# A change to a kernel

A Trainium2 kernel in raw Bass. Each change is traced through the code before it is run; then its result is given, and at the end why.

## The inputs

From the reference program:

~~~python
D_MODEL = 2048
BATCH = 1
SEQ = 256
DEPTH = 1
HEAD_DIM = 64
N_FOX_HEADS = 16
N_DIL_HEADS = 16
FOX_WIDTH = N_FOX_HEADS * HEAD_DIM
DIL_WIDTH = N_DIL_HEADS * HEAD_DIM
MIX_WIDTH = FOX_WIDTH + DIL_WIDTH
ROPE_THETA = 500000.0
ROPE_DIM = HEAD_DIM // 4
DILATED_PAIRS = ((128, 1), (512, 4), (2048, 16))
Q_BLOCK = 128
PEER_HEADS = 8
PEER_N_KEYS = 128
PEER_N_EXPERTS = PEER_N_KEYS * PEER_N_KEYS
PEER_KEY_DIM = 256
PEER_HALF = PEER_KEY_DIM // 2
PEER_TOPK = 16
PEER_TOKEN_BLOCK = 128
RMS_EPS = 1e-6
IN_COLS = 3 * FOX_WIDTH + N_FOX_HEADS + 3 * DIL_WIDTH
MIX_WIDTH_2 = D_MODEL
SWA_WIDTH = 3 * MIX_WIDTH_2 // 8
SWA_HEADS = SWA_WIDTH // HEAD_DIM
SWA_KV_HEADS = SWA_HEADS // 3
SWA_GROUP = SWA_HEADS // SWA_KV_HEADS
WINDOW = 128
SWA_BLOCK = 128
REL_BUCKETS = 32
REL_MAX_DIST = 128
GLA_WIDTH = 3 * MIX_WIDTH_2 // 8
GLA_HEADS = 4
GLA_DV = GLA_WIDTH // GLA_HEADS
GLA_DK = GLA_DV // 2
GLA_LOWRANK = 16
GLA_CHUNK = 64
GATE_NORMALIZER = 16.0
GATE_LOG_MIN = -1.0
def setup_inputs(seed=0):
    out = dict(first_inputs(seed))
    for name, value in second_inputs(seed + 1).items():
        if name != "x":
            out[name + "_2"] = value
    return out
def setup_inputs(seed=0):
    import zlib
    import numpy as np
    out = dict(_drawn_inputs(seed))
    spreads = {}
    factors = {'fox_out_gain': 4.153,
     'dil_out_gain': 3.711,
     'ffn_norm_gain': 22.267,
     'swa_sinks_2': 8.0,
     'gla_gate_b_2': 3.729,
     'gla_norm_2': 10.525,
     'sb_out_norm_2': 8.475,
     'swa_out_norm_2': 4.149,
     'norm_mlp_2': 2.997}
    for name, (base, spread) in spreads.items():
        noise = np.random.default_rng([zlib.crc32(name.encode()), seed]).standard_normal(out[name].shape)
        drawn = base * np.exp(spread * noise) if base else spread * noise
        out[name] = __import__('jax').numpy.asarray(drawn.astype(out[name].dtype))
    for name, factor in factors.items():
        out[name] = (out[name] * factor).astype(out[name].dtype)
    return out
~~~

## The kernel

This version passes the check below. Parts that the changes do not touch are left out, as marked.

~~~python
from contextlib import ExitStack
import numpy as np
import concourse.bass as bass
from concourse import mybir
ALU = mybir.AluOpType
ACT = mybir.ActivationFunctionType
F32 = mybir.dt.float32
F32R = mybir.dt.float32r
BF16 = mybir.dt.bfloat16
U32 = mybir.dt.uint32
AX = mybir.AxisListType.X
P = 128
S = 256
NT = S // P
D = 2048
KT = D // P
HD = 64
EPS = 1e-6
NEG = -1e30
SUB = 8
RING = 4
WIDE = 512
IN1 = 6160
FQ, FK, FV, FG, DQ, DK, DV = 0, 1024, 2048, 3072, 3088, 4112, 5136
FOX_H = DIL_H = 16
IN2 = 5136
AQ, AK, AV, BQ, BK, BV, BR, BL, CQ, CK, CV = 0, 768, 1024, 1280, 1664, 2048, 2816, 3584, 3600, 4112, 4624
SWA_H, SWA_G = 12, 3
GLA_H, GLA_K, GLA_V, GLA_R = 4, 96, 192, 16
SB_H = 8
PH, TOPK, NKEY = 8, 16, 128
HALF_J = 64
N1, NB1 = 440, 14
N2, NB2 = 428, 12
PEER_ROUNDS, MLP_ROUNDS = 8, 4
C_IDENT, C_IOTA = 0, 128
K_UTRI, K_ONES, K_SUF, K_GTRI, K_GBLK, K_COS, K_SIN, K_HALF, K_MASK, K_COUNT, K_STRICT = (
    0, 128, 256, 384, 512, 640, 656, 672, 674, 1058, 1442)
K_COLS = 1570
TW = 383
def fixed_constants():
    out = np.zeros((P, 256), np.float32)
    out[:, C_IDENT:C_IDENT + P] = np.eye(P)
    out[:, C_IOTA:C_IOTA + P] = np.arange(P)
    return out
# ... lines 46 to 83 left out
def build(nc, a, out):
    ctx = ExitStack()
    with ctx:
        def sb(name, shape, dt=F32, stack=ctx):
            return stack.enter_context(nc.sbuf_tensor(name, shape, dt))
        def sem(name):
            return ctx.enter_context(nc.semaphore(name))
        raw = sb("raw", [P, RING, 2 * WIDE])
        w_hi = sb("w_hi", [P, RING, 2 * WIDE], F32R)
        w_lo = sb("w_lo", [P, RING, 2 * WIDE], F32R)
        h = sb("h", [P, NT, D])
        fix = sb("fix", [P, 256])
        ident_b = sb("ident_b", [P, P], BF16)
        back = sb("back", [P, NT, WIDE])
        stats = sb("stats", [P, 4, 16])
        big = sb("big", [P, 18464])
        proj1 = big[:, 0:NT * IN1].rearrange("p (t n) -> p t n", t=NT)
        proj2 = big[:, 0:NT * IN2].rearrange("p (t n) -> p t n", t=NT)
        mix = big[:, 12320:16416].rearrange("p (t n) -> p t n", t=NT)
        gain = big[:, 16416:18464]
        last_gain = big[:, 0:D]
        pq = big[:, 0:4096].rearrange("p (t n) -> p t n", t=NT)
        pqT = big[:, 4096:8192].rearrange("p (g s) -> p g s", g=16)
        skT = big[:, 8192:10240].rearrange("p (g n) -> p g n", g=16)
        sc = big[:, 10240:14336].rearrange("p (t g n) -> p t g n", t=NT, g=16)
        cand = big[:, 14336:16384]
        top_v = big[:, 0:512].rearrange("p (t g k) -> p t g k", t=NT, g=16)
        top_i = big[:, 512:1024].rearrange("p (t g k) -> p t g k", t=NT, g=16)
        top_f = big[:, 1024:1536].rearrange("p (t g k) -> p t g k", t=NT, g=16)
        best_v = big[:, 1536:1792].rearrange("p (t g k) -> p t g k", t=NT, g=PH)
        best_c = big[:, 1792:2048].rearrange("p (t g k) -> p t g k", t=NT, g=PH)
        rank = big[:, 2048:2560].rearrange("p (s t n) -> p s t n", s=2, t=NT)
        ranku = big[:, 2560:2816]
        chosen = big[:, 2816:3584].rearrange("p (s t n) -> p s t n", s=3, t=NT)
        gsum = big[:, 3584:3616].rearrange("p (s n) -> p s n", s=2)
        scr = big[:, 3616:3872]
        chosenT = big[:, 16416:17184].rearrange("p (s n) -> p s n", s=3)
        gates = big[:, 0:S * HALF_J].rearrange("p (s j) -> p j s", j=HALF_J)
        gates_w = big[:, 0:S * HALF_J]
        hid = big[:, 17184:18208].rearrange("p (t n) -> p t n", t=NT)
        with ExitStack() as part:
            x_hi = sb("x_hi", [P, KT, S], F32R, part)
            x_lo = sb("x_lo", [P, KT, S], F32R, part)
            a_hi = sb("a_hi", [P, KT, S], F32R, part)
            a_lo = sb("a_lo", [P, KT, S], F32R, part)
        with ExitStack() as part:
            sb("beside", [P, 2 * KT * S], F32, part)
            one1 = sb("one1", [P, 4, 8, P], F32, part)
            is2 = sb("is2", [P, 4, 8, HALF_J], F32, part)
            one2 = sb("one2", [P, 4, 8, HALF_J], F32, part)
        with ExitStack() as part:
            qkT = sb("qkT", [HD, 2, 2 * S], F32, part)
            prob = sb("prob", [P, 2, 3 * P], F32, part)
            probT = sb("probT", [P, 2, 3 * P], F32, part)
            hs = sb("hs", [P, 4, 5, 2], F32, part)
            fg = sb("fg", [P, 4, 2, 16], F32, part)
            c8 = sb("c8", [16, S], F32, part)
            c_rest = sb("c_rest", [16, S], F32, part)
            c_mid = sb("c_mid", [16, S], BF16, part)
            c_parts = sb("c_parts", [80, 2, S], BF16, part)
            rope = sb("rope", [P, 4, 32, 8], F32, part)
            biased = sb("biased", [P, 2, 3 * P], F32, part)
            g_log = sb("g_log", [P, NT, 384], F32, part)
            g_tmp = sb("g_tmp", [P, 384], F32, part)
            q_dec = sb("q_dec", [P, NT, 384], F32, part)
            k_inv = sb("k_inv", [P, NT, 384], F32, part)
        with ExitStack() as part:
            sb("beside_x", [P, 2 * KT * S], F32, part)
            kc = sb("kc", [P, K_COLS], F32, part)
            mask_b = sb("mask_b", [P, 3 * P], BF16, part)
            fbias = sb("fbias", [P, 16], F32, part)
            sinks = sb("sinks", [P, SWA_H], F32, part)
            buck = sb("buck", [33, TW + 1], F32, part)
            rel = sb("rel", [33, SWA_H], F32, part)
            relrow = sb("relrow", [SWA_H, TW + 1], F32, part)
            gw = sb("gw", [33, 384], F32, part)
            blT = sb("blT", [33, S], F32, part)
            k_end = sb("k_end", [P, NT, 2, 384], F32, part)
            with ExitStack() as fox:
                pick = sb("pick", [80, FOX_H, S], BF16, fox)
            with ExitStack() as swa:
                bias_t = sb("bias_t", [P, SWA_H, S], F32, swa)
            g_dec = sb("g_dec", [GLA_K, 4], F32, part)
            qdT = sb("qdT", [GLA_K, 4, P], F32, part)
            state = sb("state", [GLA_K, 4, GLA_V], F32, part)
            g_sc = sb("g_sc", [P, P], F32, part)
            sbw = sb("sbw", [P, 4, 3 * P], F32, part)
        with ExitStack() as part:
            sb("beside_qk", [P, 1024], F32, part)
# ... lines 173 to 176 left out
        ps = ctx.enter_context(nc.psum_tensor("ps", [P, 8, 512], F32))
        ps_flat = ps[:].rearrange("p b n -> p (b n)")
        rel_rows = nc.dram_tensor("rel_rows", (SWA_H, P, TW + 1), F32, kind="Internal").ap()
        hid_rows = nc.dram_tensor("hid_rows", (4 * PEER_ROUNDS, P, NT * WIDE), F32, kind="Internal").ap()
        ident = fix[:, C_IDENT:C_IDENT + P]
        iota = fix[:, C_IOTA:C_IOTA + P]
        def KC(at, n=P):
            return kc[:, at:at + n]
# ... lines 185 to 205 left out
        ch_turned, ch_copied = sem("ch_turned"), sem("ch_copied")
        one1_made, is2_made, one2_made, g_summed, g_copied = sem("one1_made"), sem("is2_made"), sem("one2_made"), sem("g_summed"), sem("g_copied")
        bl_turned, bl_copied, gpre_made = sem("bl_turned"), sem("bl_copied"), sem("gpre_made")
        gla_abs, gla_soft, gla_log = sem("gla_abs"), sem("gla_soft"), sem("gla_log")
# ... lines 210 to 227 left out
        def after(name):
            b, x, y, nb = sections[name]
            kind = {"in1": (1, 0), "query": (1, 0), "in2": (1, 0), "out1": (0, 1), "out2": (0, 1)}.get(name, (.5, .5))
            return b + nb, x + int(nb * kind[0]), y + int(nb * kind[1])
        def bank(parity, t):
            return 2 * parity + t
        def over_blocks(eng, nb, block):
            block(0, 0)
            block(1, 1)
            if nb == 4:
                block(2, 0)
                block(3, 1)
            else:
                with eng.Fori(0, nb // 2 - 1) as i:
                    block(2 * i + 2, 0)
                    block(2 * i + 3, 1)
        GATES_AT = {0: 74, 1: 4}
        def batches_at(half, pos):
            return [m for m in range(32) if GATES_AT[half] + 3 * m // 2 == pos]
        def static(v):
            return isinstance(v, int)
# ... lines 249 to 255 left out
        def _(sp):
            def load(B, c, src):
                q = SUB * B + c
                if not static(q) or q >= RING:
                    sp.wait_ge(lo_made, q - RING + 1)
                n = src.shape[1] * src.shape[2]
                sp.dma_start(raw[:, c % RING, 0:n], src.rearrange("p k n -> p (k n)")).then_inc(raw_loaded[c % RING], 16)
            def gemm(name, w):
                b0, _, _, nb = sections[name]
                def blk(b, parity):
                    for c in range(SUB):
                        load(b0 + b, c, w[b, c])
                over_blocks(sp, nb, blk)
            def rounds(name, first_round, count, w_in, w_out):
                b0 = sections[name][0]
                def one(r):
                    for i in range(8):
                        for c in range(SUB):
                            w = w_in if i < 4 else w_out
                            load(b0 + 8 * r + i, c, w[4 * (first_round + r) + i % 4, c])
                one(0)
                with sp.Fori(1, count) as r:
                    one(r)
# ... lines 279 to 282 left out
            def phase(up, nd, nu):
                for i in range(4):
                    for c in range(SUB):
                        w = a["peer_up"][4 * nu + i, c] if up else a["peer_down"][4 * nd + i, c]
                        load(b0 + 4 * (nd + nu) + i, c, w)
# ... lines 288 to 297 left out
                phase(True, 8, r + 4)
            gemm("in2", a["w_in_2"])
            gemm("out2", a["w_out_2"])
            rounds("mlp", 0, MLP_ROUNDS, a["w_mlp_in_2"], a["w_mlp_out_2"])
            sp.wait_ge(normed, NT * len(norms))
            sp.dma_start(out[0].rearrange("(t p) d -> p t d", p=P), h[:]).then_inc(out_stored, 16)
            sp.wait_ge(out_stored, 16)
        @block.gpsimd
        def _(pool):
            steps = [0]
            def step(ins):
                steps[0] += 1
                ins.then_inc(pool_step, 1)
                pool.wait_ge(pool_step, steps[0])
            def spread(dst, row):
                return pool.dma_start(dst, row.partition_broadcast(P))
            pool.dma_start(fix[:], a["fix"]).then_inc(fix_loaded, 16)
            pool.dma_start(h[:], a["x"][0].rearrange("(t p) d -> p t d", p=P)).then_inc(x_loaded, 16)
            spread(gain, a["attn_norm_gain"][0]).then_inc(gain_loaded, 16)
            pool.dma_start(kc[:], a["kc"]).then_inc(kc_loaded, 16)
            spread(fbias[:], a["forget_bias"][0]).then_inc(small_loaded, 16)
            pool.wait_ge(fix_loaded, 16)
            nc.gpsimd.memset(pick[:], 0.0).then_inc(pick_made, 1)
            pool.wait_ge(pick_made, 1)
            for at in (0, 32, 64):
                nc.gpsimd.tensor_copy(pick[at:at + 16], fix[at:at + 16, C_IDENT + at:C_IDENT + at + 16].unsqueeze(2)
                                      .to_broadcast([16, FOX_H, S])).then_inc(pick_made, 1)
            pool.wait_ge(normed, NT * 1)
            spread(gain[:, 0:1024], a["fox_out_gain"][0]).then_inc(gain_loaded, 16)
            spread(gain[:, 1024:2048], a["dil_out_gain"][0]).then_inc(gain_loaded, 16)
            pool.wait_ge(normed, NT * 2)
            spread(gain, a["ffn_norm_gain"][0]).then_inc(gain_loaded, 16)
            pool.wait_ge(chunk_used, SUB * after("query")[0])
            pool.dma_start(skT, a["peer_sub_keys"]).then_inc(small_loaded, 16)
            for half in range(2):
                base = 32 * half
                def batch(n, slot, half=half, base=base):
                    pool.wait_ge(is2_made, base + n + 1)
                    at = bass.ds(8 * n, 8)
                    nc.gpsimd.tensor_tensor(
                        one2[:, slot], is2[:, slot],
                        chosenT[:, 2, at].unsqueeze(2).to_broadcast([P, 8, HALF_J]), ALU.mult).then_inc(one2_made, 1)
                with pool.Fori(0, 8) as i:
                    for slot in range(4):
                        batch(4 * i + slot, slot)
            pool.wait_ge(added_out, after("peer")[2])
            spread(gain, a["final_norm_gain"]).then_inc(gain_loaded, 16)
            pool.wait_ge(normed, NT * 4)
            spread(gain, a["norm_mix_2"][0]).then_inc(gain_loaded, 16)
            step(nc.gpsimd.memset(gw[:], 0.0))
            step(nc.gpsimd.memset(blT[:], 0.0))
            step(nc.gpsimd.memset(blT[32:33, :], 1.0))
            nc.gpsimd.memset(rel[32:33, :], 1.0).then_inc(rel_ready, 1)
            pool.dma_start(kc[:], a["kc"]).then_inc(kc_loaded, 16)
            pool.dma_start(rel[0:32, :], a["rel_bias_2"]).then_inc(small_loaded, 16)
            pool.dma_start(buck[:], a["buck"]).then_inc(small_loaded, 16)
            pool.dma_start(gw[0:GLA_R, :], a["gla_gate_w_2"][0]).then_inc(small_loaded, 16)
            pool.dma_start(gw[32:33, :], a["gla_gate_b_2"]).then_inc(small_loaded, 16)
            spread(sinks[:], a["swa_sinks_2"][0]).then_inc(small_loaded, 16)
            pool.wait_ge(row_copied, 1)
            for p in range(4):
                pool.dma_start(rel_rows[:, 32 * p:32 * p + 32, :],
                               relrow[:].unsqueeze(1).to_broadcast([SWA_H, 32, TW + 1])).then_inc(rows_stored, 16)
            pool.wait_ge(rows_stored, 64)
            sheared = rel_rows.rearrange("h q x -> h (q x)")[:, 127:127 + P * TW]
            sheared = sheared.rearrange("h (q x) -> q h x", x=TW)[:, :, 0:S]
            pool.dma_start(bias_t[:], sheared).then_inc(bias_loaded, 16)
            pool.wait_ge(normed, NT * 5)
            spread(gain[:, 0:768], a["swa_out_norm_2"][0]).then_inc(gain_loaded, 16)
            for i in range(GLA_H):
                spread(gain[:, 768 + GLA_V * i:768 + GLA_V * (i + 1)], a["gla_norm_2"][0]).then_inc(gain_loaded, 16)
            spread(gain[:, 1536:2048], a["sb_out_norm_2"][0]).then_inc(gain_loaded, 16)
            pool.wait_ge(normed, NT * 6)
            spread(gain, a["norm_mlp_2"][0]).then_inc(gain_loaded, 16)
            pool.wait_ge(normed, NT * 7)
            spread(last_gain, a["norm_final_2"]).then_inc(gain_loaded, 16)
        def split_hi(act, B, c, n):
            q = SUB * B + c
            act.wait_ge(raw_loaded[c % RING], 16 * (2 * B + c // RING + 1))
            if not static(q) or q >= RING:
                act.wait_ge(chunk_used, q - RING + 1)
            act.activation(w_hi[:, c % RING, 0:2 * n], raw[:, c % RING, 0:2 * n], ACT.Copy).then_inc(hi_made, 1)
        def split_lo(dve, B, c, n):
            q = SUB * B + c
            dve.wait_ge(hi_made, q + 1)
            nc.vector.tensor_tensor(w_lo[:, c % RING, 0:2 * n], raw[:, c % RING, 0:2 * n],
                                    w_hi[:, c % RING, 0:2 * n].bitcast(F32), ALU.subtract).then_inc(lo_made, 1)
        @block.scalar
        def _(act):
            steps = [0]
            def step(ins):
                steps[0] += 1
                ins.then_inc(act_step, 1)
                act.wait_ge(act_step, steps[0])
# ... lines 392 to 412 left out
            def turn_hi(k):
                for g in range(8):
                    act.wait_ge(x_turned, 8 * k + g + 1)
                    act.activation(x_hi[:, 2 * g:2 * g + 2, :].rearrange("p k s -> p (k s)"), ps[:, 4 + g % 2, :],
                                   ACT.Copy).then_inc(x_hi_made, 1)
            def drain(B, parity, n, dst):
                act.wait_ge(chunk_used, SUB * (B + 1))
                for t in range(NT):
                    last = act.activation(dst(t), ps[:, bank(parity, t), 0:n], ACT.Copy)
                last.then_inc(copied_out, 1)
            def gemm(name, n, dst):
                b0, _, _, nb = sections[name]
                def place(b):
                    return lambda t: dst[:, t, bass.ds(b * n, n)]
                def blk(b, parity):
                    for c in range(SUB):
                        if c == 3 and dst is not None and not (static(b) and b == 0):
                            drain(b0 + b - 1, 1 - parity, n, place(b - 1))
                        split_hi(act, b0 + b, c, n)
                over_blocks(act, nb, blk)
                if dst is not None:
                    drain(b0 + nb - 1, 1, n, place(nb - 1))
            def rounds(name, h0, count, func):
                b0 = sections[name][0]
                def one(r):
                    for i in range(8):
                        B = b0 + 8 * r + i
# ... lines 440 to 453 left out
                def split_hidden(r, i):
                    pair = ps[:, 4 + 2 * (i % 2):6 + 2 * (i % 2), :].rearrange("p b n -> p (b n)")
                    act.wait_ge(hid_turned, h0 + 4 * r + i + 1)
                    act.activation(pair, pair, ACT.Square).then_inc(hid_full, 1)
                    act.wait_ge(hid_full, h0 + 4 * r + i + 1)
                    act.activation(a_hi[:, 4 * i:4 * i + 4, :].rearrange("p k s -> p (k s)"), pair,
                                   ACT.Copy).then_inc(hid_hi, 1)
# ... lines 461 to 463 left out
            def copy_qk(i):
                act.wait_ge(qk_turned, i + 1)
                if i >= 2:
                    act.wait_ge(scored, i - 1)
                act.activation(qkT[:, i % 2, :], ps[0:HD, 6 + i % 2, :], ACT.Copy).then_inc(qk_copied, 1)
# ... lines 469 to 513 left out
            def spill(n):
                act.wait_ge(copied_out, c0 + n + 1)
                act.dma_start(hid_rows[n], hid.rearrange("p t n -> p (t n)")).then_inc(spilled, 16)
            def reload(n):
                act.wait_ge(spilled, 16 * (n + 1))
                if not static(n) or n > 0:
                    act.wait_ge(hid_turned, n)
                act.dma_start(back[:].rearrange("p t n -> p (t n)"), hid_rows[n]).then_inc(reloaded, 16)
            def split_gated(n, pair):
                act.wait_ge(hid_full, n + 1)
                act.activation(a_hi[:, 4 * pair[0]:4 * pair[0] + 4, :].rearrange("p k s -> p (k s)"),
                               ps[:, pair[1]:pair[1] + 2, :].rearrange("p b n -> p (b n)"), ACT.Copy).then_inc(hid_hi, 1)
            def copy_gates(half, n):
                act.wait_ge(g_summed, 32 * half + n + 1)
                act.activation(gates_w[:, 8 * HALF_J * n:8 * HALF_J * (n + 1)], ps[:, 6 + n % 2, :], ACT.Copy).then_inc(g_copied, 1)
            def phase(up, nd, nu, prev_up, fill_next, extra=None, more=True):
                for i in range(4):
# ... lines 531 to 563 left out
            def beside(base, half):
                def extra(pos):
# ... lines 566 to 571 left out
                    if half == 0 and pos == 71:
                        act.wait_ge(ch_turned, 3)
                        for s in range(3):
                            act.activation(chosenT[:, s, :], ps[:, 4 + s // 2, S * (s % 2):S * (s % 2) + S], ACT.Copy).then_inc(ch_copied, 1)
                    for n in batches_at(half, pos - 4):
                        copy_gates(half, n)
# ... lines 578 to 650 left out
        def _(dve):
            V = nc.vector
            steps = [0]
            def step(ins):
                steps[0] += 1
                ins.then_inc(dve_step, 1)
                dve.wait_ge(dve_step, steps[0])
# ... lines 658 to 680 left out
            def turn_lo(k):
                for g in range(8):
                    dve.wait_ge(x_hi_made, 8 * k + g + 1)
                    V.tensor_tensor(x_lo[:, 2 * g:2 * g + 2, :].rearrange("p k s -> p (k s)"), ps[:, 4 + g % 2, :],
                                    x_hi[:, 2 * g:2 * g + 2, :].rearrange("p k s -> p (k s)").bitcast(F32),
                                    ALU.subtract).then_inc(x_lo_made, 1)
            def add_block(B, parity, at):
                dve.wait_ge(chunk_used, SUB * (B + 1))
                for t in range(NT):
                    last = V.tensor_tensor(h[:, t, at * WIDE:(at + 1) * WIDE], ps[:, bank(parity, t), :],
                                           h[:, t, at * WIDE:(at + 1) * WIDE], ALU.add)
                last.then_inc(added_out, 1)
            def gemm(name, n, adds):
                b0, _, _, nb = sections[name]
                def blk(b, parity):
                    for c in range(SUB):
                        if c == 3 and adds and b > 0:
                            add_block(b0 + b - 1, 1 - parity, b - 1)
                        split_lo(dve, b0 + b, c, n)
                over_blocks(dve, nb, blk)
                if adds:
                    add_block(b0 + nb - 1, 1, nb - 1)
            def rounds(name, h0, count):
                b0 = sections[name][0]
                def rest(r, i):
                    dve.wait_ge(hid_hi, h0 + 4 * r + i + 1)
                    pair = ps[:, 4 + 2 * (i % 2):6 + 2 * (i % 2), :].rearrange("p b n -> p (b n)")
                    V.tensor_tensor(a_lo[:, 4 * i:4 * i + 4, :].rearrange("p k s -> p (k s)"), pair,
                                    a_hi[:, 4 * i:4 * i + 4, :].rearrange("p k s -> p (k s)").bitcast(F32),
                                    ALU.subtract).then_inc(hid_lo, 1)
                def one(r, first):
                    for i in range(8):
                        B = b0 + 8 * r + i
                        for c in range(SUB):
                            if c == 3 and (i >= 5 or (i == 0 and not first)):
                                add_block(B - 1, (i - 1) % 2, (i - 5) % 4 if i else 3)
                            split_lo(dve, B, c, WIDE)
                            if c == 4 and 2 <= i <= 4:
                                rest(r, i - 2)
                            if c == 7 and i == 4:
                                rest(r, 3)
# ... lines 722 to 725 left out
            def max_head(i):
                dve.wait_ge(scored, i + 1)
                if i >= 4:
                    dve.wait_ge(head_out, i - 3)
                s, src = hs[:, i % 4], ps[:, 4 + i % 2]
                V.reduce_max(s[:, 0, 0:1], src[:, 0:P], AX)
                step(V.reduce_max(s[:, 0, 1:2], src[:, P:3 * P], AX))
                V.tensor_scalar(s[:, 1, :], s[:, 0, :], -(HD ** -0.5), None, ALU.mult).then_inc(max_made, 1)
            def max_swa(i):
                j = i - FOX_H - DIL_H
                dve.wait_ge(scored, i + 1)
                dve.wait_ge(head_out, i - 3)
                s, src, dst = hs[:, i % 4], ps[:, 4 + i % 2], biased[:, i % 2]
                V.scalar_tensor_tensor(out=dst[:, 0:P], in0=src[:, 0:P], scalar=HD ** -0.5, in1=bias_t[:, j, P:2 * P],
                                       op0=ALU.mult, op1=ALU.add)
                step(V.scalar_tensor_tensor(out=dst[:, P:3 * P], in0=src[:, P:3 * P], scalar=HD ** -0.5,
                                            in1=bias_t[:, j, :], op0=ALU.mult, op1=ALU.add))
                V.reduce_max(s[:, 0, 0:1], dst[:, 0:P], AX)
                step(V.reduce_max(s[:, 0, 1:2], dst[:, P:3 * P], AX))
                V.tensor_scalar(s[:, 1, :], s[:, 0, :], sinks[:, j:j + 1], -1.0, ALU.max, ALU.mult).then_inc(max_made, 1)
            def count_head(i):
                dve.wait_ge(exp_made, i + 1)
                s = hs[:, i % 4]
                for n, (at, w) in enumerate(((0, P), (P, 2 * P))):
                    last = V.tensor_tensor_reduce(prob[:, i % 2, at:at + w], prob[:, i % 2, at:at + w],
                                                  KC(K_COUNT + at, w), 1.0, 0.0, ALU.mult, ALU.add, s[:, 2, n:n + 1])
                last.then_inc(counted, 1)
            def copy_p(i):
                dve.wait_ge(p_turned, i + 1)
                if i >= 2:
                    dve.wait_ge(pv_made, i - 1)
                V.tensor_copy(probT[:, i % 2, :], ps[:, i % 2, 0:3 * P]).then_inc(p_copied, 1)
            def out_head(i, at, sink=False):
                s = hs[:, i % 4]
                dve.wait_ge(pv_made, i + 1)
                if sink:
                    step(V.tensor_tensor(s[:, 2, :], s[:, 2, :], s[:, 4, :], ALU.add))
                step(V.reciprocal(s[:, 3, :], s[:, 2, :]))
                for t in range(NT):
                    last = V.tensor_scalar(mix[:, t, at:at + HD], ps[:, 2 + i % 2, HD * t:HD * t + HD],
                                           s[:, 3, t:t + 1], None, ALU.mult)
                last.then_inc(head_out, 1)
# ... lines 768 to 772 left out
            dve.wait_ge(small_loaded, 16)
            step(V.tensor_tensor(fg[:, 0], proj1[:, :, FG:FG + 16], fbias[:].unsqueeze(1).to_broadcast([P, NT, 16]), ALU.add))
            step(V.tensor_scalar(fg[:, 1], fg[:, 0], -1.0, None, ALU.mult))
            V.tensor_tensor(fg[:, 1], fg[:, 1], fg[:, 0], ALU.max).then_inc(gate_abs, 1)
            dve.wait_ge(gate_soft, 1)
            V.scalar_tensor_tensor(out=fg[:, 0], in0=fg[:, 0], scalar=0.0, in1=fg[:, 3], op0=ALU.min,
                                   op1=ALU.subtract).then_inc(gate_log, 1)
            step(V.memset(c_parts[:], 0.0))
            dve.wait_ge(kc_loaded, 16)
            V.tensor_copy(mask_b[:], KC(K_MASK, 3 * P)).then_inc(masks_made, 1)
            dve.wait_ge(cum_copied, 1)
            step(V.tensor_copy(c_parts[0:16, 0], c8[:]))
            step(V.tensor_tensor(c_rest[:], c8[:], c_parts[0:16, 0], ALU.subtract))
            step(V.tensor_copy(c_mid[:], c_rest[:]))
            V.tensor_copy(c_parts[32:48, 0], c_mid[:])
            step(V.tensor_tensor(c8[:], c_rest[:], c_mid[:], ALU.subtract))
            step(V.tensor_copy(c_parts[64:80, 0], c8[:]))
            V.tensor_scalar(c_parts[:, 1], c_parts[:, 0], -1.0, None, ALU.mult).then_inc(c_split, 1)
            for t in range(NT):
                qk = proj1[:, t, DQ:DQ + 2 * 1024].rearrange("p (n d) -> p n d", d=HD)
                x1, x2 = qk[:, :, 0:8], qk[:, :, 8:16]
                cos = KC(K_COS + 8 * t, 8).unsqueeze(1).to_broadcast([P, 32, 8])
                sin = KC(K_SIN + 8 * t, 8).unsqueeze(1).to_broadcast([P, 32, 8])
                V.tensor_tensor(rope[:, 0], x1, cos, ALU.mult)
                V.tensor_tensor(rope[:, 1], x2, sin, ALU.mult)
                V.tensor_tensor(rope[:, 2], x2, cos, ALU.mult)
                step(V.tensor_tensor(rope[:, 3], x1, sin, ALU.mult))
                V.tensor_tensor(x1, rope[:, 0], rope[:, 1], ALU.subtract)
                V.tensor_tensor(x2, rope[:, 2], rope[:, 3], ALU.add).then_inc(roped, 1)
                dve.wait_ge(roped, t + 1)
# ... lines 803 to 818 left out
            def best(v, i, vals, work):
                step(V.max(v[:, 0:8], vals))
                V.max_index(i[:, 0:8].bitcast(U32), v[:, 0:8], vals)
                step(V.match_replace(work, v[:, 0:8], vals, -3.0e38))
                step(V.max(v[:, 8:16], work))
                step(V.max_index(i[:, 8:16].bitcast(U32), v[:, 8:16], work))
            def best_keys(t, g):
                if g % 4 == 0:
                    dve.wait_ge(sc_copied, 4 * t + g // 4 + 1)
                best(top_v[:, t, g], top_i[:, t, g], sc[:, t, g, :], scr[:, 0:NKEY])
            def all_sums(t):
                sums = cand.rearrange("p (g a b) -> p g a b", g=PH, a=TOPK)
                for g in range(PH):
                    last = V.tensor_tensor(sums[:, g], top_v[:, t, 2 * g].unsqueeze(2).to_broadcast([P, TOPK, TOPK]),
                                           top_v[:, t, 2 * g + 1].unsqueeze(1).to_broadcast([P, TOPK, TOPK]), ALU.add)
                step(last)
            def best_pairs(t, g):
                best(best_v[:, t, g], best_c[:, t, g], cand[:, 256 * g:256 * g + 256], scr)
            bv = big[:, 1536:1792].rearrange("p (g k) -> p g k", k=TOPK)
            def ranks():
                step(V.tensor_copy(big[:, 1024:1536], big[:, 512:1024].bitcast(U32)))
                code = big[:, 1792:2048].bitcast(U32)
                step(V.tensor_scalar(ranku.bitcast(U32), code, 4, None, ALU.logical_shift_right))
                step(V.tensor_copy(big[:, 2048:2304], ranku.bitcast(U32)))
                step(V.tensor_scalar(ranku.bitcast(U32), code, 15, None, ALU.bitwise_and))
                step(V.tensor_copy(big[:, 2304:2560], ranku.bitcast(U32)))
                step(V.tensor_copy(gsum[:, 0, :].unsqueeze(2), bv[:, :, 0:1]))
                V.tensor_tensor(bv, bv, gsum[:, 0, :].unsqueeze(2).to_broadcast([P, 16, TOPK]), ALU.subtract).then_inc(gate_diff, 1)
            def look_up(s, t, part):
                hot = cand.rearrange("p (n k) -> p n k", k=TOPK)
                if part == 0:
                    step(V.tensor_tensor(hot, rank[:, s, t].unsqueeze(2).to_broadcast([P, P, TOPK]),
                                         iota[:, 0:TOPK].unsqueeze(1).to_broadcast([P, P, TOPK]), ALU.is_equal))
                if part == 1:
                    for g in range(PH):
                        hg = hot[:, TOPK * g:TOPK * g + TOPK, :]
                        last = V.tensor_tensor(hg, hg, top_f[:, t, 2 * g + s].unsqueeze(1).to_broadcast([P, TOPK, TOPK]), ALU.mult)
                    step(last)
                if part == 2:
                    step(V.tensor_reduce(chosen[:, s, t], hot, AX, ALU.add))
            def softmax_gates():
                dve.wait_ge(gate_exp, 1)
                step(V.tensor_reduce(gsum[:, 0, :], bv, AX, ALU.add))
                step(V.reciprocal(gsum[:, 1, :], gsum[:, 0, :]))
                V.tensor_tensor(chosen[:, 2].rearrange("p t (g k) -> p (t g) k", k=TOPK), bv,
                                gsum[:, 1, :].unsqueeze(2).to_broadcast([P, 16, TOPK]), ALU.mult).then_inc(chosen_made, 1)
            def search(pos):
                if pos < 32:
                    best_keys(pos // 16, pos % 16)
                elif pos < 50:
                    t, g = divmod(pos - 32, 9)
                    all_sums(t) if g == 0 else best_pairs(t, g - 1)
                elif pos == 50:
                    ranks()
                elif pos < 63:
                    n = pos - 51
                    look_up(n // 6, n // 3 % 2, n % 3)
                elif pos == 63:
                    softmax_gates()
            def batch(half, n):
                if half == 0 and n == 0:
                    dve.wait_ge(ch_copied, 3)
                if half == 1 and n == 0:
                    dve.wait_ge(chunk_used, SUB * (b0 + 40))
                if half or n >= 4:
                    dve.wait_ge(g_summed, 32 * half + n - 3)
                at = slice(8 * n, 8 * n + 8)
                V.tensor_tensor(one1[:, n % 4], iota.unsqueeze(1).to_broadcast([P, 8, P]),
                                chosenT[:, 0, at].unsqueeze(2).to_broadcast([P, 8, P]), ALU.is_equal).then_inc(one1_made, 1)
                V.tensor_tensor(is2[:, n % 4],
                                iota[:, HALF_J * half:HALF_J * half + HALF_J].unsqueeze(1).to_broadcast([P, 8, HALF_J]),
                                chosenT[:, 1, at].unsqueeze(2).to_broadcast([P, 8, HALF_J]), ALU.is_equal).then_inc(is2_made, 1)
            b0 = sections["peer"][0]
            def fill(n, g, local):
                dve.wait_ge(hid_turned, n + 1)
                pair = ps[:, 4 + 2 * (g % 2):6 + 2 * (g % 2), :].rearrange("p b (k s) -> p (b k) s", s=S)
                V.tensor_tensor(pair, pair, gates[:, bass.ds(16 * local + 4 * g, 4), :], ALU.mult).then_inc(hid_full, 1)
            def rest(n, g):
                dve.wait_ge(hid_hi, n + 1)
                pair = ps[:, 4 + 2 * (g % 2):6 + 2 * (g % 2), :].rearrange("p b n -> p (b n)")
                V.tensor_tensor(a_lo[:, 4 * g:4 * g + 4, :].rearrange("p k s -> p (k s)"), pair,
                                a_hi[:, 4 * g:4 * g + 4, :].rearrange("p k s -> p (k s)").bitcast(F32),
                                ALU.subtract).then_inc(hid_lo, 1)
            def phase(up, nd, nu, prev_up, fill_next, half, extra=None):
                for i in range(4):
                    B = b0 + 4 * (nd + nu) + i
                    for c in range(SUB):
                        if c == 3 and (prev_up if i == 0 else up):
                            add_block(B - 1, (i - 1) % 2, (i - 1) % 4)
                        split_lo(dve, B, c, WIDE)
                        if i == 3 and fill_next:
                            f = nu + 1 if up else nu
                            if c == 5:
                                fill(4 * f, 0, f - 4 * half)
                            if c == 6:
                                rest(4 * f, 0)
                            if c == 7:
                                fill(4 * f + 1, 1, f - 4 * half)
                        if i == 0 and up:
                            if c == 0:
                                rest(4 * nu + 1, 1)
                            if c == 1:
                                fill(4 * nu + 2, 2, nu - 4 * half)
                            if c == 2:
                                rest(4 * nu + 2, 2)
                            if c == 3:
                                fill(4 * nu + 3, 3, nu - 4 * half)
                            if c == 4:
                                rest(4 * nu + 3, 3)
                        if extra:
                            extra(SUB * i + c)
            def beside(base, half):
                def extra(pos):
                    pos += base
                    if half == 0:
                        search(pos)
                    for n in batches_at(half, pos):
                        batch(half, n)
                    if half == 0 and pos == 124 or half == 1 and pos == 60:
                        dve.wait_ge(g_copied, 32 * half + 32)
                return extra
# ... lines 940 to 970 left out
            for t in range(NT):
# ... lines 972 to 976 left out
                step(V.scalar_tensor_tensor(out=g_tmp[:], in0=ps[:, 1 + t, 0:384], scalar=0.0, in1=q_dec[:, t],
                                            op0=ALU.min, op1=ALU.subtract))
                V.tensor_scalar(g_log[:, t], g_tmp[:], 1.0 / 16.0, -1.0, ALU.mult, ALU.max).then_inc(gla_log, 1)
            for t in range(NT):
                dve.wait_ge(gla_exp, 2 * t + 1)
                step(V.tensor_copy(g_tmp[:], ps[:, 1, 0:384]))
                V.tensor_tensor(k_end[:, t, 0], g_tmp[:], ps[:, 0, 0:384], ALU.subtract).then_inc(gla_ops, 1)
                step(V.scalar_tensor_tensor(out=q_dec[:, t], in0=q_dec[:, t], scalar=GLA_K ** -0.5,
                                            in1=proj2[:, t, BQ:BQ + 384], op0=ALU.mult, op1=ALU.mult))
# ... lines 986 to 1012 left out
            for n in range(1, SB_H + 6):
# ... lines 1014 to 1026 left out
                if 2 <= n <= SB_H + 1:
                    i = n - 2
                    dve.wait_ge(sb_soft, i + 1)
                    step(V.scalar_tensor_tensor(out=sbb[:, i % 4], in0=sbz[:, i % 4], scalar=0.0, in1=sbt[:, i % 4],
                                                op0=ALU.min, op1=ALU.subtract))
                    step(V.tensor_tensor(sb1[:, i % 4], sbb[:, i % 4], sbz[:, i % 4], ALU.subtract))
                    V.tensor_tensor(sb1[:, i % 4, 0:P], sb1[:, i % 4, 0:P], KC(K_STRICT), ALU.mult)
                    V.tensor_tensor(sb1[:, i % 4, 2 * P:3 * P], sb1[:, i % 4, 2 * P:3 * P], KC(K_STRICT),
# ... lines 1035 to 1063 left out
        def _(pe):
            mm = pe.matmul
            def turn(k, due):
                due()
                for g in range(8):
                    if g >= 2 or k > 0:
                        pe.wait_ge(x_lo_made, 8 * k + g - 1)
                    for kk in range(2):
                        for t in range(NT):
                            at = 2 * g + kk
                            last = pe.transpose(ps[:, 4 + g % 2, kk * S + t * P:kk * S + t * P + P],
                                                mix[:, t, at * P:at * P + P], ident)
                    last.then_inc(x_turned, 1)
# ... lines 1077 to 1089 left out
            def gemm(name, k, n, kind):
                b0, acts, adds, nb = sections[name]
                pe.wait_ge(x_lo_made, 8 * k + 8)
                sem_, base = (copied_out, acts) if kind == "act" else (added_out, adds)
                def blk(b, parity):
                    if not static(b) or b >= 2:
                        pe.wait_ge(sem_, base + b - 1)
                    for c in range(SUB):
                        chunk(b0 + b, parity, c, n, x_hi, x_lo)
                over_blocks(pe, nb, blk)
            def rounds(name, h0, count):
                b0, acts, adds, _ = sections[name]
                def turn_hidden(r, i):
                    pe.wait_ge(copied_out, acts + 4 * r + i + 1)
                    free = h0 + 4 * r + i - 1
                    if not static(free) or free > 0:
                        pe.wait_ge(hid_lo, free)
                    for jj in range(4):
                        for t in range(NT):
                            last = pe.transpose(ps[:, 4 + 2 * (i % 2) + jj // 2, (jj % 2) * S + t * P:(jj % 2) * S + t * P + P],
                                                hid[:, t, jj * P:jj * P + P], ident)
                    last.then_inc(hid_turned, 1)
# ... lines 1112 to 1131 left out
            def turn_qk(i, src, q, k):
                if i >= 2:
                    pe.wait_ge(qk_copied, i - 1)
                for n, at in enumerate((q, k)):
                    for t in range(NT):
                        last = pe.transpose(ps[0:HD, 6 + i % 2, n * S + t * P:n * S + t * P + P], src[:, t, at:at + HD], ident)
                last.then_inc(qk_turned, 1)
# ... lines 1139 to 1153 left out
            def turn_p(i, due, count):
                pe.wait_ge(due, count)
                if i >= 2:
                    pe.wait_ge(p_copied, i - 1)
                for b in range(3):
                    last = pe.transpose(ps[:, i % 2, b * P:b * P + P], prob[:, i % 2, b * P:b * P + P], ident)
                last.then_inc(p_turned, 1)
            def pv(i, due, count, pT, v0, v1):
                pe.wait_ge(due, count)
                if i >= 2:
                    pe.wait_ge(head_out, i - 1)
                o = ps[:, 2 + i % 2]
                mm(o[:, 0:HD], pT[:, 0:P], v0, start=True, stop=True)
                mm(o[:, HD:2 * HD], pT[:, P:2 * P], v0, start=True, stop=False)
                mm(o[:, HD:2 * HD], pT[:, 2 * P:3 * P], v1, start=False, stop=True).then_inc(pv_made, 1)
# ... lines 1169 to 1200 left out
            turn(1, lambda: pe.wait_ge(normed, NT * 2))
            gemm("out1", 1, WIDE, "add")
            turn(2, lambda: pe.wait_ge(normed, NT * 3))
            gemm("query", 2, WIDE, "act")
            pe.wait_ge(copied_out, after("query")[1])
            for g in range(8):
                if g >= 2:
                    pe.wait_ge(pq_copied, g - 1)
                for kk in range(2):
                    for t in range(NT):
                        at = 2 * g + kk
                        last = pe.transpose(ps[:, 4 + g % 2, kk * S + t * P:kk * S + t * P + P], pq[:, t, at * P:at * P + P], ident)
                last.then_inc(pq_turned, 1)
            pe.wait_ge(pq_copied, 8)
            pe.wait_ge(small_loaded, 32)
            for n in range(8):
                t, g = n // 4, n % 4
                if n >= 2:
                    pe.wait_ge(sc_copied, n - 1)
                for j in range(4):
                    last = mm(ps[:, 6 + n % 2, j * P:j * P + P], pqT[:, 4 * g + j, t * P:t * P + P], skT[:, 4 * g + j, :],
                              start=True, stop=True)
                last.then_inc(sc_made, 1)
            pe.wait_ge(sc_copied, 8)
            b0, c0, d0, _ = sections["peer"]
            def turn_chosen():
                pe.wait_ge(chosen_made, 1)
                for s in range(3):
                    for t in range(NT):
                        last = pe.transpose(ps[:, 4 + s // 2, S * (s % 2) + t * P:S * (s % 2) + t * P + P], chosen[:, s, t], ident)
                    last.then_inc(ch_turned, 1)
            def batch(half, n):
                pe.wait_ge(one1_made, 32 * half + n + 1)
                pe.wait_ge(one2_made, 32 * half + n + 1)
                if half == 1 and n == 0:
                    pe.wait_ge(hid_lo, 16)
                if half or n >= 2:
                    pe.wait_ge(g_copied, 32 * half + n - 1)
                for j in range(8):
                    last = mm(ps[:, 6 + n % 2, HALF_J * j:HALF_J * (j + 1)], one1[:, n % 4, j, :], one2[:, n % 4, j, :],
                              start=True, stop=True)
                last.then_inc(g_summed, 1)
            def turn_back(n, g):
                pe.wait_ge(reloaded, 16 * (n + 1))
                if not static(n) or n >= 2:
                    pe.wait_ge(hid_lo, n - 1)
                for jj in range(4):
                    for t in range(NT):
                        last = pe.transpose(ps[:, 4 + 2 * (g % 2) + jj // 2, (jj % 2) * S + t * P:(jj % 2) * S + t * P + P],
                                            back[:, t, jj * P:jj * P + P], ident)
                last.then_inc(hid_turned, 1)
            def phase(up, nd, nu, prev_up, fill_next, extra=None):
                for i in range(4):
                    if (prev_up if i < 2 else up):
                        pe.wait_ge(added_out, d0 + 4 * nu + i - 1)
                    elif static(nd) and nd == 0 and i < 2:
                        pe.wait_ge(copied_out, c0)
                    else:
                        pe.wait_ge(copied_out, c0 + 4 * nd + i - 1)
                    for c in range(SUB):
                        if up and i == 0 and c % 2 == 0:
                            pe.wait_ge(hid_lo, 4 * nu + c // 2 + 1)
                        chunk(b0 + 4 * (nd + nu) + i, i % 2, c, WIDE, a_hi if up else x_hi, a_lo if up else x_lo)
                        if i == 3 and fill_next and c % 2:
                            turn_back(4 * (nu + 1 if up else nu) + c // 2, c // 2)
                        if extra:
                            extra(SUB * i + c)
            def beside(base, half):
                def extra(pos):
                    pos += base
                    if half == 0 and pos == 67:
                        turn_chosen()
                    for n in batches_at(half, pos + 1):
                        batch(half, n)
                    if half == 0 and pos == 122 or half == 1 and pos == 58:
                        pe.wait_ge(g_copied, 32 * half + 32)
                return extra
            for r in range(4):
                phase(False, r, 0, False, r == 3, beside(32 * r, 0) if r > 1 else None)
            with pe.Fori(0, 2) as r:
# ... lines 1281 to 1387 left out
def blocks_of(w, n):
    k, m = w.shape
    return w.reshape(k // 256, 2, P, m // n, n).transpose(3, 0, 2, 1, 4)
def kernel(**inputs):
# ... lines 1392 to 1413 left out
    for name, v in arrays.items():
        maps[f"in_{name}"] = v = np.ascontiguousarray(v)
        aps[name] = nc.dram_tensor(f"in_{name}", v.shape, mybir.dt.from_np(v.dtype), kind="ExternalInput").ap()
    out = nc.dram_tensor("out_0", (1, S, D), F32, kind="ExternalOutput").ap()
# ... lines 1418 to 1420 left out
~~~

## The check

Each version is built for the chip and then run in the instruction-level simulator with its race detector on. The run must end, and the outputs must be finite and agree with the reference within bounds. A version can fail by a data race, a semaphore race, a deadlock, NaN or inf, wrong values, a read of memory that it has not written, or a refusal by the build. The simulator fills memory that was never written with NaN and refuses most reads of bytes that still belong to an earlier tile.

## Change 1, to the kernel above

~~~diff
--- before.py
+++ after.py
@@ -128,9 +128,13 @@
             a_lo = sb("a_lo", [P, KT, S], F32R, part)
         with ExitStack() as part:
             sb("beside", [P, 2 * KT * S], F32, part)
-            one1 = sb("one1", [P, 4, 8, P], F32, part)
-            is2 = sb("is2", [P, 4, 8, HALF_J], F32, part)
-            one2 = sb("one2", [P, 4, 8, HALF_J], F32, part)
+            one1 = sb("one1", [P, 4, 8, P], BF16, part)
+            is2 = sb("is2", [P, 4, 8, HALF_J], BF16, part)
+            one2 = sb("one2", [P, 4, 3, 8, HALF_J], BF16, part)
+            gate_b = sb("gate_b", [P, 3, S], BF16, part)
+            index_b = sb("index_b", [P, 2, S], BF16, part)
+            iota_b = sb("iota_b", [P, P], BF16, part)
+            gate_left = sb("gate_left", [P, S], F32, part)
         with ExitStack() as part:
             qkT = sb("qkT", [HD, 2, 2 * S], F32, part)
             prob = sb("prob", [P, 2, 3 * P], F32, part)
@@ -334,9 +338,11 @@
                 def batch(n, slot, half=half, base=base):
                     pool.wait_ge(is2_made, base + n + 1)
                     at = bass.ds(8 * n, 8)
-                    nc.gpsimd.tensor_tensor(
-                        one2[:, slot], is2[:, slot],
-                        chosenT[:, 2, at].unsqueeze(2).to_broadcast([P, 8, HALF_J]), ALU.mult).then_inc(one2_made, 1)
+                    for part in range(3):
+                        last = nc.gpsimd.tensor_tensor(
+                            one2[:, slot, part], is2[:, slot],
+                            gate_b[:, part, at].unsqueeze(2).to_broadcast([P, 8, HALF_J]), ALU.mult)
+                    last.then_inc(one2_made, 1)
                 with pool.Fori(0, 8) as i:
                     for slot in range(4):
                         batch(4 * i + slot, slot)
@@ -878,16 +884,23 @@
             def batch(half, n):
                 if half == 0 and n == 0:
                     dve.wait_ge(ch_copied, 3)
+                    V.tensor_copy(index_b[:], chosenT[:, 0:2, :])
+                    V.tensor_copy(iota_b[:], iota)
+                    step(V.tensor_copy(gate_b[:, 0], chosenT[:, 2, :]))
+                    step(V.tensor_tensor(gate_left[:], chosenT[:, 2, :], gate_b[:, 0], ALU.subtract))
+                    step(V.tensor_copy(gate_b[:, 1], gate_left[:]))
+                    step(V.tensor_tensor(gate_left[:], gate_left[:], gate_b[:, 1], ALU.subtract))
+                    step(V.tensor_copy(gate_b[:, 2], gate_left[:]))
                 if half == 1 and n == 0:
                     dve.wait_ge(chunk_used, SUB * (b0 + 40))
                 if half or n >= 4:
                     dve.wait_ge(g_summed, 32 * half + n - 3)
                 at = slice(8 * n, 8 * n + 8)
-                V.tensor_tensor(one1[:, n % 4], iota.unsqueeze(1).to_broadcast([P, 8, P]),
-                                chosenT[:, 0, at].unsqueeze(2).to_broadcast([P, 8, P]), ALU.is_equal).then_inc(one1_made, 1)
+                V.tensor_tensor(one1[:, n % 4], iota_b[:].unsqueeze(1).to_broadcast([P, 8, P]),
+                                index_b[:, 0, at].unsqueeze(2).to_broadcast([P, 8, P]), ALU.is_equal).then_inc(one1_made, 1)
                 V.tensor_tensor(is2[:, n % 4],
-                                iota[:, HALF_J * half:HALF_J * half + HALF_J].unsqueeze(1).to_broadcast([P, 8, HALF_J]),
-                                chosenT[:, 1, at].unsqueeze(2).to_broadcast([P, 8, HALF_J]), ALU.is_equal).then_inc(is2_made, 1)
+                                iota_b[:, HALF_J * half:HALF_J * half + HALF_J].unsqueeze(1).to_broadcast([P, 8, HALF_J]),
+                                index_b[:, 1, at].unsqueeze(2).to_broadcast([P, 8, HALF_J]), ALU.is_equal).then_inc(is2_made, 1)
             b0 = sections["peer"][0]
             def fill(n, g, local):
                 dve.wait_ge(hid_turned, n + 1)
@@ -1237,8 +1250,9 @@
                 if half or n >= 2:
                     pe.wait_ge(g_copied, 32 * half + n - 1)
                 for j in range(8):
-                    last = mm(ps[:, 6 + n % 2, HALF_J * j:HALF_J * (j + 1)], one1[:, n % 4, j, :], one2[:, n % 4, j, :],
-                              start=True, stop=True)
+                    for part in range(3):
+                        last = mm(ps[:, 6 + n % 2, HALF_J * j:HALF_J * (j + 1)], one1[:, n % 4, j, :],
+                                  one2[:, n % 4, part, j, :], start=(part == 0), stop=(part == 2))
                 last.then_inc(g_summed, 1)
             def turn_back(n, g):
                 pe.wait_ge(reloaded, 16 * (n + 1))
~~~

### Trace

1. The diff, hunk by hunk.
 - Allocation overlay: `one1`, `is2` become BF16. `one2` becomes BF16 `[P, 4, 3, 8, HALF_J]`. New are `gate_b`, `index_b`, `iota_b` (BF16) and `gate_left` (F32), all in the block after `beside`.
 - Pool `batch`: three multiplies per slot from `is2` and `gate_b`, with one `one2_made` increment on the last.
 - DVE `batch`: under `half == 0 and n == 0`, seven instructions fill the new tensors. The `is_equal` pairs now read `iota_b` and `index_b`, with increments on `one1_made` and `is2_made` as before.
 - PE `batch`: three accumulating matmuls per `j` into bank `6 + n % 2`, with one `g_summed` increment.

2. Space. Per partition: `one1` 4·8·128·2 = 8192, `is2` 4096, `one2` 4·3·8·64·2 = 12288, `gate_b` 1536, `index_b` 1024, `iota_b` 256, `gate_left` 1024. The sum is 28416 bytes, against 16384 + 8192 + 8192 = 32768 before. The block shrinks, so no space is lost.

3. Which bytes these are. Each `with ExitStack() as part:` block closes before the next opens, so the blocks overlay one another. `beside` is 2·16·256·4 = 32768 bytes, the size of `x_hi` plus `x_lo`. The new tensors therefore start where `a_hi` starts. With offset 0 at `a_hi`, `a_hi` is 0–16384 and `a_lo` 16384–32768. `one1` is 0–8192, `is2` 8192–12288, `one2` 12288–24576, `gate_b` 24576–26112, `index_b` 26112–27136, `iota_b` 27136–27392, `gate_left` 27392–28416. The last four lie in `a_lo` from its byte 8192 on, which is `a_lo[:, 8:12, :]` (4096 bytes, up to 28672).

4. First fill, half 0. Is each value there before its reader? `dve.wait_ge(ch_copied, 3)` follows all three ACT copies into `chosenT`. `index_b` and `iota_b` are written unstepped, but the next `step(...)` waits on a later instruction of the strict FIFO VectorE queue, and four more steps follow. The first `is_equal` is behind all of them. The `gate_left` chain is stepped at every dependency. Indices 0..127 are exact in bf16, and three bf16 pieces reconstruct a gate closely. Pool reads `gate_b` after `is2_made`, which follows the last step. Half 0 reads what it should.

5. Slot reuse in half 0. At n = 4, slot 0: DVE waits `g_summed >= 1`, which PE raises after its last matmul of batch 0. PE had waited `one2_made >= 1`, and Pool raises that on its third multiply. Could the first two multiplies still be running on some Q7 core? Each core works on its own partitions in order, and the Trainium skill's GPSIMD engine page says completion needs all eight cores. A core that finished multiply three has gone past its first two. At n = 31, `g_summed >= 28` guards slot 3 in the same way. That closes.

6. PE accumulation. For each `j`, `start=(part == 0)`, then two adds, then stop, before the next `j` opens in the same bank. The Trainium skill's PSUM page says a first matmul clears the bank's written bits but not the data. Columns of earlier `j` are finished and receive no later adds, so they keep their sums. Both operands are BF16 with fp32 output. `pe.wait_ge(g_copied, 32 * half + n - 1)` still guards the bank. No fault here.

7. Operand legality. Pool multiplies BF16 SBUF tensors and touches no PSUM. DVE subtracts a BF16 tensor from an F32 one, as the printed `c_rest` line also does. No reduction writes a narrow type. No printed line gives the build cause to refuse.

8. Half 0 handover to `a_hi`/`a_lo`. The DVE `extra` at `pos == 124` waits `g_copied >= 32`. That position is i = 3, c = 4 with base 96. `fill(4 * f, 0, ...)` comes at c = 5 and `rest(4 * f, 0)` at c = 6. So the first write of `a_lo` follows all uses in half 0, including Pool's reads of `gate_b`. This is ordered.

9. Do the new tensors survive until half 1? The up phase runs `rest(4 * nu + 2, 2)`, which writes `a_lo[:, 4 * g:4 * g + 4, :]` with g = 2, thus `a_lo[:, 8:12, :]`, offsets 24576–28672. That covers `gate_b`, `index_b`, `iota_b` and `gate_left` completely. Half 1 begins with `dve.wait_ge(chunk_used, SUB * (b0 + 40))`, and on PE with `pe.wait_ge(hid_lo, 16)`. The value 16 means four up phases of four `rest` calls each, so g = 2 has been written four times by then.

10. Are they refilled? The fill stands only under `if half == 0 and n == 0`. The `half == 1 and n == 0` branch holds only the wait. No other printed line writes `index_b`, `iota_b` or `gate_b`. Before the change, half 1 read `iota` in `fix` and `chosenT` in `big` at 16416:17184, outside this overlay. Those copies remain valid, but nothing in half 1 reads them.

11. What half 1 computes. First trip, n = 0: `one1[:, 0]` compares `a_lo` bit patterns in `iota_b` with `a_lo` bit patterns in `index_b`. Last trip, n = 31, does the same with columns 248..255. `a_lo` holds rounding remainders of gated activations, mostly zero because only 128 of 16384 experts are chosen per token. Zero equals zero, so the "one-hot" rows are mostly ones, and `gate_b` supplies remainder halves instead of gates. `gates` for keys 64..127 become unrelated numbers, which `fill` multiplies into hidden values that go into `h`.

12. Is this first seen as a race? The `rest` writes precede half 1's `is_equal` on the DVE queue, with the `chunk_used` wait between them. Pool's read waits on `is2_made` raised after that. Clobbering write and read are ordered. The waits carry unchanged counts, so no deadlock arises. The bytes have been written, so no unwritten read either.

13. Could inf or NaN come first? The low half of an fp32 remainder read as bf16 can have a large exponent, so huge gates are possible and a squared norm could overflow. A remainder after rounding has few significant bits, so a full exponent is unlikely; `norm` is left out, so this stays open.

14. Weighing. The certain fault on every schedule is stale contents of `index_b`, `iota_b` and `gate_b` in half 1, overwritten by `rest(..., 2)`. The forecast is wrong values, with inf on the way as the second possibility.

Verdict before the run: it gives wrong values (chance of passing: 3 in 100).

### Result

The version read memory that it had not written, or went out of bounds.

~~~text
RuntimeError: Attempt to read data for sbuf tensor iota_b (id: 25) accessed memory that's potentially conflicting with
  - a_lo (line 88, 
~~~

## Trying a fix

Steps 9 and 10 found this: the refused read is of `iota_b`, whose bytes `a_lo` took; the message is cut at "line 88". The `half == 0 and n == 0` fill is the fault. The repair must rebuild all copies after half 1's `chunk_used` wait.

~~~diff
--- before.py
+++ after.py
@@ -885,4 +885,7 @@
                 if half == 0 and n == 0:
                     dve.wait_ge(ch_copied, 3)
+                if half == 1 and n == 0:
+                    dve.wait_ge(chunk_used, SUB * (b0 + 40))
+                if n == 0:
                     V.tensor_copy(index_b[:], chosenT[:, 0:2, :])
                     V.tensor_copy(iota_b[:], iota)
@@ -892,6 +895,4 @@
                     step(V.tensor_tensor(gate_left[:], gate_left[:], gate_b[:, 1], ALU.subtract))
                     step(V.tensor_copy(gate_b[:, 2], gate_left[:]))
-                if half == 1 and n == 0:
-                    dve.wait_ge(chunk_used, SUB * (b0 + 40))
                 if half or n >= 4:
                     dve.wait_ge(g_summed, 32 * half + n - 3)
~~~

Half 1 now rebuilds `index_b`, `iota_b` and `gate_b` from `chosenT` and `fix`, which no printed line overwrites between the halves. The `chunk_used` wait puts PE's `a_lo` reads first, and `is2_made` holds Pool behind the rebuild. Five more steps are counted by the same helper, and no tensor grows. A left-out reader of `a_lo`, or a detector complaint about the unstepped copies, remains possible but unlikely. Chance of passing: 88 in 100.

The patched version passed the check.

The run bears out the refill in half 1; that it must come after PE's reads of `a_lo` follows from the code, since no version with the refill elsewhere was run. The patched version was not run on a chip. The patch cures the fault and keeps all of the change. It gives up the single fill: seven VectorE instructions, five of them stepped, run a second time. The copies could instead be kept outside `a_hi` and `a_lo`, if space allows, and filled once.

## Why change 1 failed

The deciding rule is printed under "The check": most reads of bytes that still belong to an earlier tile are refused. In the passing kernel `iota` lay in `fix` and `chosenT` in `big`, outside this overlay, and `one1`, `is2` and `one2` were rewritten for every batch. A chip would be harmed too (not run): the code makes half 1 compare remainder bits and multiply by them.

The trace in hindsight. Steps 9 and 10 found the cause. Step 12 went wrong: "The bytes have been written, so no unwritten read either." It tested only for never-written bytes. The check as printed also "refuses most reads of bytes that still belong to an earlier tile", and step 9 had just shown `a_lo` written over all four new tensors. Those two facts together give a refusal at the first half 1 read, before any value reaches an output. Step 14 therefore ranked a later consequence first, with "The forecast is wrong values".

Step 11's "mostly ones" was not fully shown: 128 experts of 16384 bounds the average share of nonzero remainders over all experts, not the share in the bytes under `iota_b` and `index_b`. That the data are wrong does not depend on it. Step 13's open question of inf never came up, since the failing run stopped earlier.

The passing run of the patched version showed no second fault behind this one.

To carry over. When constants are hoisted into an overlay shared with another tensor, follow every later write to those bytes up to the last read, not just the first. Under this checker, most reads of such an overwritten copy are refused, before wrong values can be compared.
